# A change to a kernel

A Trainium2 kernel in raw Bass. Each change is traced through the code before it is run; then its result is given, and at the end why.

## The inputs

From the reference program:

~~~python
D_MODEL = 1024
BATCH = 1
SEQ = 1024
DEPTH = 1
DEC_BATCH = 1
DEC_SEQ = 32
PAST_LEN = 256
CHUNK = 64
Q_BLOCK = 128
EPS = 1e-6
DA_HEADS = 4
DA_DK = 64
DA_DV = 2 * DA_DK
DA_QK = DA_HEADS * 2 * DA_DK
DA_WIDTH = DA_HEADS * DA_DV
GLA_HEADS = 4
GLA_DK = 64
GLA_DV = 128
GLA_KW = GLA_HEADS * GLA_DK
GLA_VW = GLA_HEADS * GLA_DV
GLA_GATE_RANK = 16
GLA_TAU = 16.0
IN_SIZES = (DA_QK, DA_QK, DA_WIDTH, DA_WIDTH, GLA_KW, GLA_KW, GLA_VW, GLA_VW, GLA_GATE_RANK, 2 * D_MODEL)
D_IN = sum(IN_SIZES)
kernel_name = "hybrid_diffattn_gla_streaming_step"
_drawn_inputs = setup_inputs
def setup_inputs(seed: int = 0) -> dict:
    key = jax.random.key(seed)
    ks = jax.random.split(key, 20)
    f32 = jnp.float32
    nrm = lambda k, shape, s: (jax.random.normal(k, shape, f32) * s)
    return {
        "x_prompt": nrm(ks[0], (BATCH, SEQ, D_MODEL), 1.0),
        "x_sample": nrm(ks[1], (DEC_BATCH, DEC_SEQ, D_MODEL), 1.0),
        "cache_k": nrm(ks[2], (DEPTH, DEC_BATCH, PAST_LEN, DA_HEADS, 2, DA_DK), 1.0),
        "cache_v": nrm(ks[3], (DEPTH, DEC_BATCH, PAST_LEN, DA_HEADS, DA_DV), 1.0),
        "state_gla": nrm(ks[4], (DEPTH, DEC_BATCH, GLA_HEADS, GLA_DK, GLA_DV), 1.0),
        "norm_in_g": 1.0 + nrm(ks[5], (DEPTH, D_MODEL), 0.02),
        "w_in": nrm(ks[6], (DEPTH, D_MODEL, D_IN), D_MODEL ** -0.5),
        "w_alpha_up": nrm(ks[7], (DEPTH, GLA_GATE_RANK, GLA_KW), GLA_GATE_RANK ** -0.5),
        "b_alpha": nrm(ks[8], (DEPTH, GLA_KW), 0.1),
        "lambda_q1": nrm(ks[9], (DEPTH, DA_DK), 0.1),
        "lambda_k1": nrm(ks[10], (DEPTH, DA_DK), 0.1),
        "lambda_q2": nrm(ks[11], (DEPTH, DA_DK), 0.1),
        "lambda_k2": nrm(ks[12], (DEPTH, DA_DK), 0.1),
        "da_norm_g": 1.0 + nrm(ks[13], (DEPTH, DA_DV), 0.02),
        "gla_norm_g": 1.0 + nrm(ks[14], (DEPTH, GLA_DV), 0.02),
        "w_branch_a": nrm(ks[15], (DEPTH, DA_WIDTH, D_MODEL), DA_WIDTH ** -0.5),
        "w_branch_b": nrm(ks[16], (DEPTH, GLA_VW, D_MODEL), GLA_VW ** -0.5),
        "w_out": nrm(ks[17], (DEPTH, D_MODEL, D_MODEL), D_MODEL ** -0.5),
        "norm_final_g": 1.0 + nrm(ks[18], (D_MODEL,), 0.02),
    }
def setup_inputs(seed=0):
    import zlib
    import numpy as np
    out = dict(_drawn_inputs(seed))
    spreads = {}
    factors = {'lambda_q1': 31.112,
     'lambda_k1': 45.773,
     'lambda_k2': 31.752,
     'da_norm_g': 37.558,
     'gla_norm_g': 30.898,
     'norm_final_g': 8.416,
     'lambda_q2': 8.0}
    for name, (base, spread) in spreads.items():
        noise = np.random.default_rng([zlib.crc32(name.encode()), seed]).standard_normal(out[name].shape)
        drawn = base * np.exp(spread * noise) if base else spread * noise
        out[name] = __import__('jax').numpy.asarray(drawn.astype(out[name].dtype))
    for name, factor in factors.items():
        out[name] = (out[name] * factor).astype(out[name].dtype)
    return out
~~~

## The kernel

This version passes the check below. Parts that the changes do not touch are left out, as marked.

~~~python
from contextlib import ExitStack
import numpy as np
import concourse.bass as bass
from concourse import mybir
D = 1024
SEQ, DEC, PAST = 1024, 32, 256
T = SEQ + DEC
P = 128
KD_ = D // P
TT = SEQ // P
NTT = TT + 1
TH = T // 3
H = 4
DK, DV = 64, 128
GDK, GDV = 64, 128
RANK = 16
EPS = 1e-6
SCALE = DK ** -0.5
LAM_INIT = 0.8 - 0.6
NLEV = 7
KC = T + PAST
O_DQ, O_DK, O_DV, O_DG = 0, 512, 1024, 1536
O_GQ, O_GK, O_GV, O_GG = 2048, 2304, 2560, 3072
O_GA, O_MG = 3584, 3600
BIG = -1e30
MG_GLA = 4
MG_ATT = (2, 2, 2, 2)
OSC = 2.0 ** -40
OCLAMP = 2.0 ** 60
LAM_BOUND = 2.0 ** 110
OINF = 2.0 ** 48
def ntok(i):
    return P if i < TT else DEC
def levels(n):
    return [l for l in range(NLEV) if (64 >> l) < n]
def groups(nt):
    return [range(b, min(b + 4, nt)) for b in range(0, nt, 4)]
def key_tiles(i):
    if i < TT:
        return [(P * k, P, k) for k in range(i + 1)]
    return [(0, DEC, TT), (DEC, P, TT + 1), (DEC + P, P, TT + 2)]
def cols_of(i):
    return (0, P * (i + 1)) if i < TT else (SEQ, DEC + PAST)
def projection_tiles():
    order = [("ga", 0, O_GA), ("gk", 0, O_GK)]
    mg = 0
# ... lines 47 to 63 left out
def stage_list(tiles):
    at = {(k, i): t for t, (k, i, _) in enumerate(tiles)}
    stages = []
    later = []
    def whole(kind, i):
        for th in range(3):
            unit(kind, i, th)
    def flush():
        while later:
            stages.append(later.pop(0))
# ... lines 74 to 93 left out
    def fillers(units, steps):
        out, done = [], 0
        for n in range(steps):
            upto = len(units) * (n + 1) // steps
            out.append(units[done:upto])
            done = upto
        return out
# ... lines 101 to 104 left out
    mg = 0
# ... lines 106 to 131 left out
    def step(h, i, units):
        def ok(n):
            return 0 <= n < NTT
        gr = len(groups(len(key_tiles(i - 1)))) if ok(i - 1) else 0
        if ok(i):
            stages.append(("aS", h, i))
        if ok(i - 3):
            stages.append(("aN", h, i - 3))
        if ok(i - 2):
            stages.append(("aV", h, i - 2))
        if ok(i - 1):
            stages.append(("aX", h, i - 1, 0))
        for u in units:
            unit(*u)
        if ok(i - 3):
            stages.append(("aO", h, i - 3))
        if ok(i):
            stages.append(("aC", h, i))
        if gr == 2:
            stages.append(("aX", h, i - 1, 1))
        if ok(i - 2):
            stages.append(("aQ", h, i - 2))
    for h in range(H):
# ... lines 155 to 165 left out
        units = []
# ... lines 167 to 174 left out
        for i in range(NTT):
            step(h, i, fill[i])
            if i == 1:
                flush()
    for i in range(3):
        step(H - 1, NTT + i, [])
    return [s for s in stages if s != ("split", len(tiles))]
def hybrid_kernel(nc, a, o):
    F = mybir.dt.float32
    R = mybir.dt.float32r
    ALU = mybir.AluOpType
    ACT = mybir.ActivationFunctionType
    AX = mybir.AxisListType
    tiles = projection_tiles()
    stages = stage_list(tiles)
    NP_ = len(tiles)
    ft_tiles = [t for t, (k, _, _) in enumerate(tiles) if k not in ("ga", "gk", "gq")]
    ft_no = {t: n for n, t in enumerate(ft_tiles)}
    silu_no = {t: n for n, t in enumerate([t for t in ft_tiles if tiles[t][0] in ("gg", "dg")])}
    tok_no = {t: n for n, t in enumerate([t for t in ft_tiles if tiles[t][0] in ("gv", "dv", "dk")])}
    NFT = 2
    pt_before, po_before, at_before, n_pofree, n_gob, n_oa = {}, {}, {}, {}, {}, {}
    ft_at = {(k, i): t for t, (k, i, _) in enumerate(tiles)}
    n_pt = n_po = n_at = 0
    frees = {"pofree": 0, "gob": 0, "oa": 0}
    for st in stages:
        pt_before[st], po_before[st], at_before[st] = n_pt, n_po, n_at
        n_pofree[st], n_gob[st], n_oa[st] = frees["pofree"], frees["gob"], frees["oa"]
        if st[0] in ("gN", "aV"):
# ... lines 204 to 212 left out
    seen = [0] * NFT
    for t in ft_tiles:
        if tiles[t][0] == "mg":
            mg_slot_no[t] = seen[ft_no[t] % NFT]
            seen[ft_no[t] % NFT] += 1
    w_in = a["w_in"].rearrange("l (k p) n -> (l p) k n", p=P)
    w_ba = a["w_branch_a"].rearrange("l (k p) n -> (l p) k n", p=P)
    w_bb = a["w_branch_b"].rearrange("l (k p) n -> (l p) k n", p=P)
    w_o = a["w_out"].rearrange("l (k p) n -> (l p) k n", p=P)
    xp, xs = a["x_prompt"], a["x_sample"]
    def x_rows(i):
        return xp[0, P * i:P * (i + 1), :] if i < TT else xs[0, :, :]
    y_p, y_s, nk_p, nv_p, ng_p, nk_s, nv_s, ng_s = o
    tanh_dram = nc.dram_tensor("merge_tanh_scratch", (16, P, T), F, kind="Internal").ap()
    ob_dram = nc.dram_tensor("gla_branch_scratch", (P, H * T), F, kind="Internal").ap()
    ctx = ExitStack()
    with ctx:
        def sem(name):
            return ctx.enter_context(nc.semaphore(name))
        def keep(name, shape, dt=F):
            return ctx.enter_context(nc.sbuf_tensor(name, shape, dt))
# ... lines 234 to 239 left out
        raw = [keep(f"w_raw{s}", [P, KD_, P]) for s in range(2)]
        w_hi = [keep(f"w_hi{s}", [P, KD_, P], R) for s in range(2)]
        w_lo = [keep(f"w_lo{s}", [P, KD_, P], R) for s in range(2)]
        FT = [keep(f"feature_stage{s}", [P, T]) for s in range(NFT)]
        OAB = keep("branch_out", [P, H, T])
        stat = keep("stats", [P, 64])
        sm = keep("softmax_stats", [P, 4, 8])
        def region(build):
            inner = ExitStack()
            got = build(lambda name, shape, dt=F: inner.enter_context(nc.sbuf_tensor(name, shape, dt)))
            inner.close()
            return got
        def region_a(kind):
            inner = ExitStack()
            def al(name, shape, dt=R):
                return inner.enter_context(nc.sbuf_tensor(name, shape, dt))
            if kind == "x":
                got = (al("x_hi", [P, KD_, T]), al("x_lo", [P, KD_, T]))
            elif kind == "branches":
                got = (al("branches_hi", [P, KD_, T]), al("branches_lo", [P, KD_, T]))
            else:
                got = (al("w_out_hi", [P, KD_, D]), al("w_out_lo", [P, KD_, D]))
            return inner, got
        for kind in ("branches", "w_out"):
            inner, got = region_a(kind)
            if kind == "branches":
                BH, BL = got
            else:
                WOH, WOL = got
# ... lines 269 to 273 left out
        g = region(lambda al: dict(
            GK=al("gla_k", [P, T]), GQ=al("gla_q", [P, T]), GV=al("gla_v", [P, NTT, 2 * GDV]),
            GG=al("gla_gate", [P, 2, T]), GA=al("gate_rank", [RANK + 1, T]),
            LA=al("log_alpha", [P, NTT, 2 * P]), LW=al("log_alpha_work", [P, NTT * 2 * P]),
            WU=al("w_alpha", [RANK + 1, 2 * P]),
            LAH=al("log_alpha_hi", [P, P], R), LAL=al("log_alpha_lo", [P, P], R),
            GM=al("level_sums", [P, NLEV + 2, P], R),
            MK=al("level_masks", [P, NLEV, 64]),
            E=[al(f"decays{s}", [P, 8, P]) for s in range(2)], QE=[al(f"q_decayed{s}", [P, 8, P]) for s in range(2)],
            KDT=[al(f"k_to_end{s}", [P, P]) for s in range(2)], ML=al("level_scores", [P, 2, NLEV, 64]),
            KSQ=al("square_junk", [P, 2, GDV]), AT=al("gla_scores", [P, 2, P]), ON=al("gla_out", [P, 2, GDV]),
            S=al("state", [P, 2, GDV]), SS=al("state_sample", [P, 2, GDV])))
        t_ = region(lambda al: dict(
            QA=[al(f"q_split{m}", [P, T], R) for m in range(2)],
            KH=[al(f"k_hi{m}", [P, KC], R) for m in range(2)],
            KL=[al(f"k_lo{m}", [P, KC], R) for m in range(2)],
            VH=al("v_hi", [P, NTT + 2, DV], R), VL=al("v_lo", [P, NTT + 2, DV], R),
            TM=al("tokens_stage", [P, NTT, P]),
            CK=al("cache_k_stage", [P, 2, P]), CV=al("cache_v_stage", [P, 2, P]),
            GATE=[al(f"da_gate{s}", [P, T]) for s in range(2)],
            P0=[al(f"probs0_{s}", [P, SEQ]) for s in range(2)], P1=al("probs1", [P, SEQ]),
            AH=al("probsT_hi", [P, TT, P], R), AL=al("probsT_lo", [P, TT, P], R),
            OS=al("da_out", [P, DV]), OC=al("da_out_scaled", [P, DV]), ONA=al("da_out_normed", [P, DV]),
            MRF=al("mask_raw", [P, P + 64]), MR=al("chunk_mask", [P, P + 64], R)))
        GMF = g["LW"][:, 0:(NLEV + 2) * P].rearrange("p (l t) -> p l t", l=NLEV + 2)
        LW9 = g["LW"][:, :].rearrange("p (i f) -> p i f", i=NTT)
        MXH, MXL, TG, mixw = region(lambda al: (al("mixed_hi", [P, KD_, T], R), al("mixed_lo", [P, KD_, T], R),
                                            al("merge_tanh", [P, 2, T]),
                                            [al(f"mix_work{s}", [P, 2, TH]) for s in range(2)]))
        PJ = [ctx.enter_context(nc.psum_tensor(f"proj_bank{s}", [P, 512], F)) for s in range(2)]
        SC = ctx.enter_context(nc.psum_tensor("score_banks", [P, 4, 512], F))
        PT = ctx.enter_context(nc.psum_tensor("transpose_bank", [P, 512], F))
        PO = ctx.enter_context(nc.psum_tensor("out_bank", [P, 512], F))
# ... lines 307 to 317 left out
        s_raw = [sem(f"w_loaded{s}") for s in range(2)]
        s_whi = sem("w_hi_written")
        s_wlo = sem("w_lo_written")
        s_unit = sem("unit_done")
        s_uout = sem("unit_out")
        s_silu = sem("silu_done")
        s_mgst = [sem(f"merge_stored{s}") for s in range(NFT)]
# ... lines 325 to 350 left out
        s_tmst = sem("tokens_stage_stored")
# ... lines 352 to 356 left out
        s_vl = sem("v_lo_written")
# ... lines 358 to 363 left out
        s_ex = sem("probs_written")
# ... lines 365 to 371 left out
        s_oa = sem("da_branch_written")
        s_lam = sem("lambda_done")
        s_lame = sem("lambda_exp")
        s_bh = sem("branch_hi")
        s_bl = sem("branch_lo")
        s_obld = sem("gla_branch_loaded")
        s_tld = [sem(f"merge_tanh_loaded{s}") for s in range(2)]
        s_ab2 = sem("branch_products_done")
        s_mixa = sem("mix_a")
        s_mix = sem("mix_done")
        s_mxh = sem("mixed_hi_written")
        s_mxl = sem("mixed_lo_written")
# ... lines 384 to 386 left out
        s_xres = [sem(f"residual_loaded{s}") for s in range(3)]
# ... lines 388 to 395 left out
        NW = NP_ + KD_ + KD_
        GH, GHU = (lambda h: h % 2), (lambda h: h // 2)
        def psum3(bank, n, c):
            return bank[:, 0:n * c].rearrange("p (a b) -> p a b", a=n)
        OAB_flat = OAB[:, :, :].rearrange("p h t -> p (h t)")
        OAB_rows = [OAB_flat[:, D * s:D * (s + 1)] for s in range(3)]
        G_bc = OAB_flat[:, 3 * D:4 * D]
        gates = [[FT[b][:, :] for b in range(2)], [TG[:, b, :] for b in range(2)]]
        def load_gates(sp, f):
            for b in range(2):
                sp.dma_start(gates[f % 2][b], tanh_dram[KD_ * b + f, :, :]).then_inc(s_tld[f % 2], 16)
        def store_y(sp, i):
            sp.wait_ge(s_yo, i + 1)
            dst = y_p[0, P * i:P * (i + 1), :] if i < TT else y_s[0, :, :]
            sp.dma_start(dst, OAB_rows[i % 3][0:ntok(i), :]).then_inc(s_yst[i % 3], 16)
        def raw_ready(eng, w):
            n = sum(32 if NP_ <= v < NP_ + KD_ else 16 for v in range(w % 2, w + 1, 2))
            eng.wait_ge(s_raw[w % 2], n)
        def halves(w):
            if w < NP_ + KD_:
                return w_hi[w % 2][:, :, :], w_lo[w % 2][:, :, :]
            c0 = P * (w - NP_ - KD_)
            return WOH[:, :, c0:c0 + P], WOL[:, :, c0:c0 + P]
        def split_hi(w):
            raw_ready(act_, w)
            if w >= NP_ + KD_:
                act_.wait_ge(s_ab2, 3 * KD_)
            elif w >= NP_ + 2:
                act_.wait_ge(s_ab2, 3 * (w - NP_ - 1))
            elif w >= 2:
                act_.wait_ge(s_unit, 3 * (w - 1))
            nc.scalar.activation(halves(w)[0], raw[w % 2][:, :, :], ACT.Copy).then_inc(s_whi, 1)
        def split_lo(w):
            dve_.wait_ge(s_whi, w + 1)
            nc.vector.tensor_tensor(halves(w)[1], raw[w % 2][:, :, :], halves(w)[0].bitcast(F),
                                    ALU.subtract).then_inc(s_wlo, 1)
        def i_pass2(tk, i):
            return i >= (1 if tk in ("gk", "gq") else 2)
        def tok(i):
            return slice(P * i, P * i + ntok(i))
        def second(ap, l, n):
            half = 64 >> l
            return ap.rearrange("p (b two w) -> p b two w", two=2, w=half)[:, 0:n // (2 * half), 1, :]
        act_, dve_ = nc.scalar, nc.vector
        def evac_parts(i, gr):
            if i < TT:
                return [(P, gr[0], gr[-1] + 1)]
            return [(DEC, 0, 1), (P, 1, 3)]
        @block.sync
        def _(sp):
# ... lines 446 to 451 left out
            def load_w(w):
                if w >= 2:
                    sp.wait_ge(s_wlo, w - 1)
                dst = raw[w % 2]
                if w < NP_:
                    c0 = tiles[w][2]
                    sp.dma_start(dst[:, :, :], w_in[:, :, c0:c0 + P]).then_inc(s_raw[w % 2], 16)
                elif w < NP_ + KD_:
                    c0 = P * (w - NP_)
                    sp.dma_start(dst[:, 0:4, :], w_ba[:, :, c0:c0 + P]).then_inc(s_raw[w % 2], 16)
                    sp.dma_start(dst[:, 4:8, :], w_bb[:, :, c0:c0 + P]).then_inc(s_raw[w % 2], 16)
                else:
                    c0 = P * (w - NP_ - KD_)
                    sp.dma_start(dst[:, :, :], w_o[:, :, c0:c0 + P]).then_inc(s_raw[w % 2], 16)
            for i in range(NTT):
                if i >= 3:
                    sp.wait_ge(s_xt, 2 * (i - 2))
                sp.dma_start(rows[i % 3][0:ntok(i), :], x_rows(i)).then_inc(s_xload[i % 3], 16)
                if i == 2:
                    load_w(0)
# ... lines 472 to 477 left out
            for st in stages:
# ... lines 479 to 482 left out
                elif kind == "mgout":
                    t = st[1]
                    slot = ft_no[t] % NFT
                    sp.wait_ge(s_uout, 3 * (t + 1))
                    sp.dma_start(tanh_dram[tiles[t][1], :, :], FT[slot][:, :]).then_inc(s_mgst[slot], 16)
                elif kind == "gE" and st[2] == 0:
                    j = st[1]
# ... lines 490 to 502 left out
                elif kind == "obout":
                    sp.wait_ge(s_gob, 2 * NTT)
                    sp.wait_ge(s_sout, 128)
                    sp.dma_start(ob_dram, OAB[:, :, :].rearrange("p h t -> p (h t)")).then_inc(s_obst, 16)
                    sp.dma_start(t_["MRF"][:, :], a["c_chunk_mask"]).then_inc(s_mrld, 16)
                elif kind == "tokens" and st[2] == 2 and tiles[st[1]][0] != "gv":
# ... lines 509 to 514 left out
                    else:
                        dp_, ds_ = dp[0, 0, :, h, :].rearrange("(i p) d -> p i d", p=P), ds[0, 0, :, h, :]
                    sp.dma_start(dp_, t_["TM"][:, 0:TT, :]).then_inc(s_tmst, 16)
                    sp.dma_start(ds_, t_["TM"][0:DEC, TT, :]).then_inc(s_tmst, 16)
                elif kind == "qprep":
                    h = st[1]
                    if h == 0:
                        sp.wait_ge(s_obst, 16)
                    else:
                        sp.wait_ge(s_vl, h)
                        sp.wait_ge(s_ckh, 4 * h)
                    sp.dma_start(t_["CK"][:, :, :], a["cache_k"][0, 0, :, h, :, :]
# ... lines 527 to 529 left out
            for s in range(NFT):
                sp.wait_ge(s_mgst[s], 16 * seen[s])
            sp.wait_ge(s_oa, H * NTT)
            for f in range(2):
                load_gates(sp, f)
            sp.wait_ge(s_bl, 1)
            sp.dma_start(OAB_flat, ob_dram).then_inc(s_obld, 16)
            for f in range(KD_):
                load_w(NP_ + 1 + f)
                if f >= 2:
                    sp.wait_ge(s_mxl, 3 * (f - 1))
                    load_gates(sp, f)
            sp.wait_ge(s_bl, 2)
            sp.dma_start(G_bc, a["norm_final_g"].rearrange("(a n) -> a n", a=1)
                         .partition_broadcast(P)[:, 0, :]).then_inc(s_gfin, 16)
            for i in range(2):
                sp.dma_start(OAB_rows[i][0:ntok(i), :], x_rows(i)).then_inc(s_xres[i], 16)
            for f in range(1, KD_):
                load_w(NP_ + KD_ + f)
            for i in range(2, NTT):
                if i >= 3:
                    sp.wait_ge(s_yst[i % 3], 16 * (i // 3))
                sp.dma_start(OAB_rows[i % 3][0:ntok(i), :], x_rows(i)).then_inc(s_xres[i % 3], 16)
                store_y(sp, i - 2)
            store_y(sp, NTT - 2)
# ... lines 555 to 557 left out
            sp.wait_ge(s_sout, 128)
            sp.wait_ge(s_tmst, 32 * 2 * H)
        @block.scalar
        def _(act):
            def square_x(i):
                act.wait_ge(s_xload[i % 3], 16 * (i // 3 + 1))
                n = ntok(i)
                if i:
                    act.wait_ge(s_xss, i)
                nc.scalar.activation(FT[0][0:n, 0:D], rows[i % 3][0:n, :], ACT.Square,
                                     accum_out=stat[0:n, i:i + 1]).then_inc(s_xss, 1)
# ... lines 569 to 580 left out
            for st in stages:
# ... lines 582 to 628 left out
                elif kind == "la":
                    LW = LW9
# ... lines 631 to 665 left out
                elif kind == "gE":
# ... lines 667 to 675 left out
                    if k + 1 < 2 * NTT:
                        j2, c2 = divmod(k + 1, NTT)
                        n2 = ntok(c2)
                        nc.scalar.activation(g["LAH"][0:n2, :], g["LA"][0:n2, c2, P * j2:P * j2 + P],
                                             ACT.Copy).then_inc(s_lahi, 1)
                elif kind == "gO":
                    n = ntok(st[2])
# ... lines 683 to 688 left out
                elif kind == "qprep":
# ... lines 690 to 695 left out
                    else:
                        act.wait_ge(s_mrld, 16)
                        nc.scalar.activation(t_["MR"][:, :], t_["MRF"][:, :], ACT.Copy).then_inc(s_mr, 1)
                    for m in range(2):
                        q = slice(64 * m, 64 * m + 64)
                        nc.scalar.activation(t_["QA"][m][q, :], x[q, :], ACT.Copy).then_inc(s_qh, 1)
                elif kind == "kprep":
                    h = st[1]
# ... lines 704 to 706 left out
                    for m in range(2):
                        for r in range(2):
                            nc.scalar.activation(t_["KH"][m][64 * r:64 * r + 64, 0:T],
                                                 x[64 * m:64 * m + 64, :], ACT.Copy).then_inc(s_kh, 1)
                elif kind == "cache":
                    h = st[1]
# ... lines 713 to 726 left out
                elif kind == "aS":
# ... lines 728 to 735 left out
                    for m in range(2):
                        act.wait_ge(s_nb, 2 * s + m + 1)
                        pm = t_["P0"][s % 2] if m == 0 else t_["P1"]
                        nc.scalar.activation(pm[0:n, 0:nk],
                                             SC[0:n, 2 * m:2 * m + 2, :].rearrange("p b c -> p (b c)")[:, 0:nk],
                                             ACT.Exp, bias=sm[0:n, s % 4, 2 + m:3 + m], scale=SCALE,
                                             accum_out=sm[0:n, s % 4, 4 + m:5 + m]).then_inc(s_ex, 1)
                elif kind == "aX":
                    h, i, q = st[1], st[2], st[3]
# ... lines 745 to 761 left out
            split_hi(NP_)
            act.wait_ge(s_unit, 3 * NP_)
            act.wait_ge(s_oa, H * NTT)
            for h in range(H):
                nc.scalar.activation(BH[:, h, :], OAB[:, h, :], ACT.Copy).then_inc(s_bh, 1)
            act.wait_ge(s_obld, 16)
            for h in range(H):
                nc.scalar.activation(BH[:, H + h, :], OAB[:, h, :], ACT.Copy).then_inc(s_bh, 1)
            for f in range(KD_):
                if f + 1 < KD_:
                    split_hi(NP_ + f + 1)
                for th in range(3):
                    v = 3 * f + th
                    act.wait_ge(s_mix, v + 1)
                    nc.scalar.activation(MXH[:, f, TH * th:TH * (th + 1)], mixw[v % 2][:, 0, :],
                                         ACT.Copy).then_inc(s_mxh, 1)
            for w in range(NP_ + KD_, NW):
                split_hi(w)
# ... lines 780 to 815 left out
        def _(dve):
            chain = [0]
            def link(ins):
                chain[0] += 1
                ins.then_inc(s_dwork, 1)
                dve.wait_ge(s_dwork, chain[0])
# ... lines 822 to 854 left out
            for st in stages:
# ... lines 856 to 866 left out
                elif kind == "la":
                    LA, LW = g["LA"], LW9
# ... lines 869 to 891 left out
                elif kind == "gE":
# ... lines 893 to 895 left out
                    E = g["E"][k % 2]
# ... lines 897 to 911 left out
                elif kind == "gL":
# ... lines 913 to 915 left out
                    L = slice(ls[0], NLEV)
                    ML, AT = g["ML"], g["AT"]
# ... lines 918 to 942 left out
                elif kind == "gO":
# ... lines 944 to 948 left out
                    S = g["S"] if c < TT else g["SS"]
# ... lines 950 to 968 left out
                elif kind == "qprep":
# ... lines 970 to 998 left out
                elif kind == "vprep":
                    h = st[1]
                    dve.wait_ge(s_vh, 3 * (h + 1))
                    V = t_["VH"], t_["VL"], t_["TM"]
# ... lines 1003 to 1069 left out
                elif kind == "aO":
# ... lines 1071 to 1075 left out
                    nc.vector.scalar_tensor_tensor(out=OAB[:, h, tok(i)], in0=PO[:, 0:n], scalar=norm_g[:, 2:3],
                                                   in1=t_["GATE"][h % 2][:, tok(i)],
                                                   op0=ALU.mult, op1=ALU.mult).then_inc(s_oa, 1)
            split_lo(NP_)
            for e in range(2):
                for h in range(H):
                    dve.wait_ge(s_bh, H * e + h + 1)
                    last = nc.vector.tensor_tensor(BL[:, H * e + h, :], OAB[:, h, :],
                                                   BH[:, H * e + h, :].bitcast(F), ALU.subtract)
                last.then_inc(s_bl, 1)
            def mixed_lo(v):
                f, th = divmod(v, 3)
                cols = slice(TH * th, TH * (th + 1))
                dve.wait_ge(s_mxh, v + 1)
                nc.vector.tensor_tensor(MXL[:, f, cols], mixw[v % 2][:, 0, :], MXH[:, f, cols].bitcast(F),
                                        ALU.subtract).then_inc(s_mxl, 1)
            for f in range(KD_):
                if f + 1 < KD_:
                    split_lo(NP_ + f + 1)
                for th in range(3):
                    v = 3 * f + th
                    cols = slice(TH * th, TH * (th + 1))
                    dve.wait_ge(s_ab2, v + 1)
                    if v >= 2:
                        dve.wait_ge(s_mxl, v - 1)
                    dve.wait_ge(s_tld[f % 2], 32 * (f // 2 + 1))
                    for b in range(2):
                        last = nc.vector.scalar_tensor_tensor(
                            out=mixw[v % 2][:, b, :], in0=gates[f % 2][b][:, cols], scalar=1.0,
                            in1=SC[:, 2 * (v % 2) + b, 0:TH], op0=ALU.add, op1=ALU.mult)
                    last.then_inc(s_mixa, 1)
                    dve.wait_ge(s_mixa, v + 1)
                    nc.vector.tensor_tensor(mixw[v % 2][:, 0, :], mixw[v % 2][:, 0, :], mixw[v % 2][:, 1, :],
                                            ALU.add).then_inc(s_mix, 1)
# ... lines 1110 to 1112 left out
            for w in range(NP_ + KD_, NW):
                split_lo(w)
            def final(i):
                n = ntok(i)
                r = OAB_rows[i % 3][0:n, :]
                dve.wait_ge(s_yrs, i + 1)
                nc.vector.scalar_tensor_tensor(out=r, in0=r, scalar=stat[0:n, 34:35], in1=G_bc[0:n, :],
                                               op0=ALU.mult, op1=ALU.mult).then_inc(s_yo, 1)
            dve.wait_ge(s_gfin, 16)
            for i in range(NTT):
                n = ntok(i)
                dve.wait_ge(s_xres[i % 3], 16 * (i // 3 + 1))
                for e in range(2):
                    y = 2 * i + e
# ... lines 1127 to 1137 left out
        def _(pe):
            def three(out, wh, wl, xh, xl, first, last):
                nc.tensor.matmul(out, wh, xh, start=first, stop=False)
                nc.tensor.matmul(out, wh, xl, start=False, stop=False)
                return nc.tensor.matmul(out, wl, xh, start=False, stop=last)
            pe.wait_ge(s_const, 16 * 8)
# ... lines 1144 to 1155 left out
            for st in stages:
                kind = st[0]
                pt, po = pt_before[st], po_before[st]
                def take_pt(n=0):
                    if pt + n:
                        pe.wait_ge(s_ptfree, pt + n)
                def take_po():
                    if n_pofree[st]:
                        pe.wait_ge(s_pofree, n_pofree[st])
                    if n_gob[st]:
                        pe.wait_ge(s_gob, n_gob[st])
                    if n_oa[st]:
                        pe.wait_ge(s_oa, n_oa[st])
                if kind == "unit":
                    t, th = st[1], st[2]
# ... lines 1171 to 1173 left out
                    if th == 0:
                        pe.wait_ge(s_wlo, t + 1)
                    if u >= 2:
                        pe.wait_ge(s_uout, u - 1)
                    for k in range(KD_):
                        last = three(bank, w_hi[t % 2][:, k, :], w_lo[t % 2][:, k, :],
                                     XH[:, k, cols], XL[:, k, cols], k == 0, k == KD_ - 1)
                    last.then_inc(s_unit, 1)
                elif kind == "la":
                    t = ft_at["ga", 0]
# ... lines 1184 to 1234 left out
                elif kind == "gO":
# ... lines 1236 to 1239 left out
                    S = g["S"] if c < TT else g["SS"]
# ... lines 1241 to 1306 left out
                elif kind == "aV":
                    h, i = st[1], st[2]
                    n = ntok(i)
                    kt = key_tiles(i)
                    pe.wait_ge(s_ptfree, pt_before["aX", h, i, len(groups(len(kt))) - 1] + 1)
                    if i == 0:
                        pe.wait_ge(s_vl, h + 1)
                    take_po()
                    for e, (_, w, vt) in enumerate(kt):
# ... lines 1316 to 1324 left out
            for f in range(KD_):
                w = NP_ + f
                pe.wait_ge(s_wlo, w + 1)
                for th in range(3):
                    v = 3 * f + th
                    cols = slice(TH * th, TH * (th + 1))
                    if v >= 2:
                        pe.wait_ge(s_mixa, v - 1)
                    for b in range(2):
                        pe.wait_ge(s_bl, b + 1)
                        for k in range(H):
                            last = three(SC[:, 2 * (v % 2) + b, 0:TH], w_hi[w % 2][:, H * b + k, :],
                                         w_lo[w % 2][:, H * b + k, :], BH[:, H * b + k, cols],
                                         BL[:, H * b + k, cols], k == 0, k == H - 1)
                    last.then_inc(s_ab2, 1)
            pe.wait_ge(s_wlo, NW)
            pe.wait_ge(s_mxl, 3 * KD_)
            for i in range(NTT):
                n = ntok(i)
                for e in range(2):
# ... lines 1345 to 1347 left out
                    cc = slice(512 * e, 512 * (e + 1))
                    for k in range(KD_):
                        last = three(SC[0:n, y % 4, :], MXH[:, k, tok(i)], MXL[:, k, tok(i)],
                                     WOH[:, k, cc], WOL[:, k, cc], k == 0, k == KD_ - 1)
                    last.then_inc(s_y, 1)
_INS = ["x_prompt", "x_sample", "cache_k", "cache_v", "state_gla", "norm_in_g", "w_in", "w_alpha_up", "b_alpha",
        "lambda_q1", "lambda_k1", "lambda_q2", "lambda_k2", "da_norm_g", "gla_norm_g",
        "w_branch_a", "w_branch_b", "w_out", "norm_final_g"]
_OUTS = [(1, SEQ, D), (1, DEC, D), (1, 1, SEQ, H, 2, DK), (1, 1, SEQ, H, DV), (1, 1, H, GDK, GDV),
# ... lines 1357 to 1373 left out
def kernel(**inputs):
    import concourse.bacc as _bacc
    from concourse.bass_utils import run_bass_kernel_spmd as _run
    nc = _bacc.Bacc("TRN2", target_bir_lowering=False, num_devices=1)
    arrays, aps = {}, {}
    for name, arr in [(n, np.ascontiguousarray(inputs[n])) for n in _INS] + list(constants().items()):
        arrays[f"in_{name}"] = arr
        aps[name] = nc.dram_tensor(f"in_{name}", arr.shape, mybir.dt.from_np(arr.dtype), kind="ExternalInput").ap()
    outs = [nc.dram_tensor(f"out_{i}", s, mybir.dt.float32, kind="ExternalOutput").ap() for i, s in enumerate(_OUTS)]
    hybrid_kernel(nc, aps, outs)
    r = _run(nc, [arrays], core_ids=[0])
    return tuple(r.results[0][f"out_{i}"] for i in range(len(_OUTS)))
~~~

## The check

Each version is built for the chip and then run in the instruction-level simulator with its race detector on. The run must end, and the outputs must be finite and agree with the reference within bounds. A version can fail by a data race, a semaphore race, a deadlock, NaN or inf, wrong values, a read of memory that it has not written, or a refusal by the build. The simulator fills memory that was never written with NaN and refuses most reads of bytes that still belong to an earlier tile.

## Change 1, to the kernel above

~~~diff
--- before.py
+++ after.py
@@ -18,6 +18,7 @@
 SCALE = DK ** -0.5
 LAM_INIT = 0.8 - 0.6
 NLEV = 7
+NBS = 2 * H - 1 + 3
 KC = T + PAST
 O_DQ, O_DK, O_DV, O_DG = 0, 512, 1024, 1536
 O_GQ, O_GK, O_GV, O_GG = 2048, 2304, 2560, 3072
@@ -173,12 +174,27 @@
         mg += more
         fill = fillers(units, NTT)
         for i in range(NTT):
+            if h == H - 1 and i == NTT - 2:
+                stages.append(("bload", 0))
+                stages.append(("bload", 1))
             step(h, i, fill[i])
             if i == 1:
                 flush()
-    for i in range(3):
+    stages.append(("bload", 2))
+    stages.append(("split", len(tiles) + 1))
+    for i, (pieces, units) in enumerate(((4, 0), (3, 0), (2, 1))):
+        for _ in range(pieces):
+            stages.append(("bsplit", sum(s[0] == "bsplit" for s in stages)))
+            if stages[-1][1] == 0:
+                stages.append(("bload", 3))
+        if units:
+            stages.append(("merge", 0))
         step(H - 1, NTT + i, [])
-    return [s for s in stages if s != ("split", len(tiles))]
+    stages.append(("bsplit", NBS - 1))
+    return stages
+def branch_pieces():
+    out = [(1, h, 0, T, None) for h in range(H)] + [(0, h, 0, T, 0) for h in range(H - 1)]
+    return out + [(0, H - 1, TH * th, TH * (th + 1), -(-TH * (th + 1) // P)) for th in range(3)]
 def hybrid_kernel(nc, a, o):
     F = mybir.dt.float32
     R = mybir.dt.float32r
@@ -316,6 +332,7 @@
         s_xh = sem("x_hi_written")
         s_xl = sem("x_lo_written")
         s_raw = [sem(f"w_loaded{s}") for s in range(2)]
+        s_raw_o = sem("w_out_loaded")
         s_whi = sem("w_hi_written")
         s_wlo = sem("w_lo_written")
         s_unit = sem("unit_done")
@@ -393,8 +410,9 @@
         s_yo = sem("y_written")
         s_yst = [sem(f"y_stored{s}") for s in range(3)]
         block = ctx.enter_context(nc.Block())
-        NW = NP_ + KD_ + KD_
-        GH, GHU = (lambda h: h % 2), (lambda h: h // 2)
+        NM = NP_ + KD_
+        NW = NM + KD_
+        pieces = branch_pieces()
         def psum3(bank, n, c):
             return bank[:, 0:n * c].rearrange("p (a b) -> p a b", a=n)
         OAB_flat = OAB[:, :, :].rearrange("p h t -> p (h t)")
@@ -408,26 +426,34 @@
             sp.wait_ge(s_yo, i + 1)
             dst = y_p[0, P * i:P * (i + 1), :] if i < TT else y_s[0, :, :]
             sp.dma_start(dst, OAB_rows[i % 3][0:ntok(i), :]).then_inc(s_yst[i % 3], 16)
+        def raw_slot(w):
+            c = w - NM
+            if 2 <= c < 6:
+                return OAB_flat[:, D * (c - 2):D * (c - 1)].rearrange("p (k n) -> p k n", k=KD_)
+            return raw[w % 2][:, :, :]
         def raw_ready(eng, w):
-            n = sum(32 if NP_ <= v < NP_ + KD_ else 16 for v in range(w % 2, w + 1, 2))
-            eng.wait_ge(s_raw[w % 2], n)
+            if 2 <= w - NM < 6:
+                eng.wait_ge(s_raw_o, 16 * (w - NM - 1))
+            else:
+                ring = [v for v in range(w % 2, w + 1, 2) if not 2 <= v - NM < 6]
+                eng.wait_ge(s_raw[w % 2], sum(32 if NP_ <= v < NM else 16 for v in ring))
         def halves(w):
-            if w < NP_ + KD_:
+            if w < NM:
                 return w_hi[w % 2][:, :, :], w_lo[w % 2][:, :, :]
-            c0 = P * (w - NP_ - KD_)
+            c0 = P * (w - NM)
             return WOH[:, :, c0:c0 + P], WOL[:, :, c0:c0 + P]
         def split_hi(w):
             raw_ready(act_, w)
-            if w >= NP_ + KD_:
+            if w >= NM:
                 act_.wait_ge(s_ab2, 3 * KD_)
             elif w >= NP_ + 2:
                 act_.wait_ge(s_ab2, 3 * (w - NP_ - 1))
             elif w >= 2:
                 act_.wait_ge(s_unit, 3 * (w - 1))
-            nc.scalar.activation(halves(w)[0], raw[w % 2][:, :, :], ACT.Copy).then_inc(s_whi, 1)
+            nc.scalar.activation(halves(w)[0], raw_slot(w), ACT.Copy).then_inc(s_whi, 1)
         def split_lo(w):
             dve_.wait_ge(s_whi, w + 1)
-            nc.vector.tensor_tensor(halves(w)[1], raw[w % 2][:, :, :], halves(w)[0].bitcast(F),
+            nc.vector.tensor_tensor(halves(w)[1], raw_slot(w), halves(w)[0].bitcast(F),
                                     ALU.subtract).then_inc(s_wlo, 1)
         def i_pass2(tk, i):
             return i >= (1 if tk in ("gk", "gq") else 2)
@@ -437,6 +463,12 @@
             half = 64 >> l
             return ap.rearrange("p (b two w) -> p b two w", two=2, w=half)[:, 0:n // (2 * half), 1, :]
         act_, dve_ = nc.scalar, nc.vector
+        mg_last = FT[ft_no[ft_at["mg", 14]] % NFT]
+        TMF = t_["TM"][:, :, :].rearrange("p i f -> p (i f)")[:, 0:T]
+        OBX = [TMF, t_["GATE"][0][:, :], mg_last[:, :], TMF]
+        def piece_of(n):
+            b, h, t0, t1, _ = pieces[n]
+            return (slice(None), H * b + h, slice(t0, t1)), (OBX[h] if b else OAB[:, h, t0:t1])
         def evac_parts(i, gr):
             if i < TT:
                 return [(P, gr[0], gr[-1] + 1)]
@@ -450,19 +482,23 @@
             sp.dma_start(norm_g[:, 0:1], a["da_norm_g"].rearrange("l p -> p l")).then_inc(s_const, 16)
             sp.dma_start(norm_g[:, 1:2], a["gla_norm_g"].rearrange("l p -> p l")).then_inc(s_const, 16)
             def load_w(w):
+                dst = raw_slot(w)
+                if 2 <= w - NM < 6:
+                    c0 = P * (w - NM)
+                    sp.dma_start(dst, w_o[:, :, c0:c0 + P]).then_inc(s_raw_o, 16)
+                    return
                 if w >= 2:
-                    sp.wait_ge(s_wlo, w - 1)
-                dst = raw[w % 2]
+                    sp.wait_ge(s_wlo, w - 5 if w >= NM + 6 else w - 1)
                 if w < NP_:
                     c0 = tiles[w][2]
-                    sp.dma_start(dst[:, :, :], w_in[:, :, c0:c0 + P]).then_inc(s_raw[w % 2], 16)
-                elif w < NP_ + KD_:
+                    sp.dma_start(dst, w_in[:, :, c0:c0 + P]).then_inc(s_raw[w % 2], 16)
+                elif w < NM:
                     c0 = P * (w - NP_)
                     sp.dma_start(dst[:, 0:4, :], w_ba[:, :, c0:c0 + P]).then_inc(s_raw[w % 2], 16)
                     sp.dma_start(dst[:, 4:8, :], w_bb[:, :, c0:c0 + P]).then_inc(s_raw[w % 2], 16)
                 else:
-                    c0 = P * (w - NP_ - KD_)
-                    sp.dma_start(dst[:, :, :], w_o[:, :, c0:c0 + P]).then_inc(s_raw[w % 2], 16)
+                    c0 = P * (w - NM)
+                    sp.dma_start(dst, w_o[:, :, c0:c0 + P]).then_inc(s_raw[w % 2], 16)
             for i in range(NTT):
                 if i >= 3:
                     sp.wait_ge(s_xt, 2 * (i - 2))
@@ -516,6 +552,18 @@
                         dp_, ds_ = dp[0, 0, :, h, :].rearrange("(i p) d -> p i d", p=P), ds[0, 0, :, h, :]
                     sp.dma_start(dp_, t_["TM"][:, 0:TT, :]).then_inc(s_tmst, 16)
                     sp.dma_start(ds_, t_["TM"][0:DEC, TT, :]).then_inc(s_tmst, 16)
+                elif kind == "bload":
+                    k = st[1]
+                    if k == 0:
+                        sp.wait_ge(s_vl, H)
+                        sp.wait_ge(s_tmst, 32 * 2 * H)
+                    elif k == 1:
+                        sp.wait_ge(s_oa, (H - 1) * NTT)
+                    elif k == 2:
+                        sp.wait_ge(s_mgst[ft_no[ft_at["mg", 14]] % NFT], 16 * seen[ft_no[ft_at["mg", 14]] % NFT])
+                    else:
+                        sp.wait_ge(s_bl, 1)
+                    sp.dma_start(OBX[k], ob_dram[:, T * k:T * (k + 1)]).then_inc(s_obld, 16)
                 elif kind == "qprep":
                     h = st[1]
                     if h == 0:
@@ -529,23 +577,27 @@
                                  .rearrange("(i p) d -> p i d", p=P)).then_inc(s_cvld, 16)
             for s in range(NFT):
                 sp.wait_ge(s_mgst[s], 16 * seen[s])
+            sp.wait_ge(s_bl, 3)
+            load_gates(sp, 0)
             sp.wait_ge(s_oa, H * NTT)
-            for f in range(2):
+            load_gates(sp, 1)
+            load_w(NP_ + 3)
+            sp.wait_ge(s_bl, NBS)
+            for c in range(2, 6):
+                load_w(NM + c)
+            for f in range(2, KD_):
+                sp.wait_ge(s_mxl, 3 * (f - 1))
                 load_gates(sp, f)
-            sp.wait_ge(s_bl, 1)
-            sp.dma_start(OAB_flat, ob_dram).then_inc(s_obld, 16)
-            for f in range(KD_):
-                load_w(NP_ + 1 + f)
-                if f >= 2:
-                    sp.wait_ge(s_mxl, 3 * (f - 1))
-                    load_gates(sp, f)
-            sp.wait_ge(s_bl, 2)
+                load_w(NP_ + 2 + f)
+            load_w(NM + 6)
+            load_w(NM + 7)
+            for i in range(3):
+                sp.wait_ge(s_wlo, NM + 3 + i)
+                if i < 2:
+                    sp.dma_start(OAB_rows[i][0:ntok(i), :], x_rows(i)).then_inc(s_xres[i], 16)
+            sp.wait_ge(s_wlo, NM + 6)
             sp.dma_start(G_bc, a["norm_final_g"].rearrange("(a n) -> a n", a=1)
                          .partition_broadcast(P)[:, 0, :]).then_inc(s_gfin, 16)
-            for i in range(2):
-                sp.dma_start(OAB_rows[i][0:ntok(i), :], x_rows(i)).then_inc(s_xres[i], 16)
-            for f in range(1, KD_):
-                load_w(NP_ + KD_ + f)
             for i in range(2, NTT):
                 if i >= 3:
                     sp.wait_ge(s_yst[i % 3], 16 * (i // 3))
@@ -686,6 +738,15 @@
                     for e in range(2):
                         nc.scalar.activation(g["KSQ"][0:n, e, :], PO[0:n, GDV * e:GDV * (e + 1)], ACT.Square,
                                              accum_out=stat[0:n, 42 + e:43 + e]).then_inc(s_gss, 1)
+                elif kind == "bsplit":
+                    n = st[1]
+                    act.wait_ge(s_unit, 3 * NP_)
+                    if n < H:
+                        act.wait_ge(s_obld, 16 * (n + 1))
+                    else:
+                        act.wait_ge(s_oa, (H - 1) * NTT + pieces[n][4])
+                    dst, src = piece_of(n)
+                    nc.scalar.activation(BH[dst], src, ACT.Copy).then_inc(s_bh, 1)
                 elif kind == "qprep":
                     h = st[1]
                     t = ft_at["dq", h]
@@ -759,23 +820,15 @@
                     act.wait_ge(s_oc, NTT * h + i + 1)
                     nc.scalar.activation(t_["OC"][0:n, :], t_["OC"][0:n, :], ACT.Square,
                                          accum_out=stat[0:n, 58:59]).then_inc(s_oss, 1)
-            split_hi(NP_)
-            act.wait_ge(s_unit, 3 * NP_)
-            act.wait_ge(s_oa, H * NTT)
-            for h in range(H):
-                nc.scalar.activation(BH[:, h, :], OAB[:, h, :], ACT.Copy).then_inc(s_bh, 1)
-            act.wait_ge(s_obld, 16)
-            for h in range(H):
-                nc.scalar.activation(BH[:, H + h, :], OAB[:, h, :], ACT.Copy).then_inc(s_bh, 1)
             for f in range(KD_):
-                if f + 1 < KD_:
+                if 1 <= f < KD_ - 1:
                     split_hi(NP_ + f + 1)
                 for th in range(3):
                     v = 3 * f + th
                     act.wait_ge(s_mix, v + 1)
                     nc.scalar.activation(MXH[:, f, TH * th:TH * (th + 1)], mixw[v % 2][:, 0, :],
                                          ACT.Copy).then_inc(s_mxh, 1)
-            for w in range(NP_ + KD_, NW):
+            for w in range(NM, NW):
                 split_hi(w)
             for i in range(NTT):
                 n = ntok(i)
@@ -966,6 +1019,11 @@
                     nc.vector.scalar_tensor_tensor(out=OAB[:, 2 * j:2 * j + 2, tok(c)], in0=psum3(PO, 2, n),
                                                    scalar=norm_g[:, 3:4], in1=g["GG"][:, :, tok(c)],
                                                    op0=ALU.mult, op1=ALU.mult).then_inc(s_gob, 1)
+                elif kind == "bsplit":
+                    n = st[1]
+                    dve.wait_ge(s_bh, n + 1)
+                    dst, src = piece_of(n)
+                    nc.vector.tensor_tensor(BL[dst], src, BH[dst].bitcast(F), ALU.subtract).then_inc(s_bl, 1)
                 elif kind == "qprep":
                     h = st[1]
                     t = ft_at["dq", h]
@@ -1076,13 +1134,6 @@
                     nc.vector.scalar_tensor_tensor(out=OAB[:, h, tok(i)], in0=PO[:, 0:n], scalar=norm_g[:, 2:3],
                                                    in1=t_["GATE"][h % 2][:, tok(i)],
                                                    op0=ALU.mult, op1=ALU.mult).then_inc(s_oa, 1)
-            split_lo(NP_)
-            for e in range(2):
-                for h in range(H):
-                    dve.wait_ge(s_bh, H * e + h + 1)
-                    last = nc.vector.tensor_tensor(BL[:, H * e + h, :], OAB[:, h, :],
-                                                   BH[:, H * e + h, :].bitcast(F), ALU.subtract)
-                last.then_inc(s_bl, 1)
             def mixed_lo(v):
                 f, th = divmod(v, 3)
                 cols = slice(TH * th, TH * (th + 1))
@@ -1090,7 +1141,7 @@
                 nc.vector.tensor_tensor(MXL[:, f, cols], mixw[v % 2][:, 0, :], MXH[:, f, cols].bitcast(F),
                                         ALU.subtract).then_inc(s_mxl, 1)
             for f in range(KD_):
-                if f + 1 < KD_:
+                if 1 <= f < KD_ - 1:
                     split_lo(NP_ + f + 1)
                 for th in range(3):
                     v = 3 * f + th
@@ -1110,7 +1161,7 @@
                     if v:
                         mixed_lo(v - 1)
             mixed_lo(3 * KD_ - 1)
-            for w in range(NP_ + KD_, NW):
+            for w in range(NM, NW):
                 split_lo(w)
             def final(i):
                 n = ntok(i)
@@ -1140,6 +1191,23 @@
                 nc.tensor.matmul(out, wh, xh, start=first, stop=False)
                 nc.tensor.matmul(out, wh, xl, start=False, stop=False)
                 return nc.tensor.matmul(out, wl, xh, start=False, stop=last)
+            def merge(v):
+                f, th = divmod(v, 3)
+                w = NP_ + f
+                cols = slice(TH * th, TH * (th + 1))
+                pe.wait_ge(s_wlo, w + 1)
+                if v < 2:
+                    pe.wait_ge(s_ex, 2 * H * NTT)
+                else:
+                    pe.wait_ge(s_mixa, v - 1)
+                for b in (1, 0):
+                    for k in range(H):
+                        if v < 3:
+                            pe.wait_ge(s_bl, k + 1 if b else H + k + 1 + (th if k == H - 1 else 0))
+                        last = three(SC[:, 2 * (v % 2) + b, 0:TH], w_hi[w % 2][:, H * b + k, :],
+                                     w_lo[w % 2][:, H * b + k, :], BH[:, H * b + k, cols],
+                                     BL[:, H * b + k, cols], k == 0, k == H - 1)
+                last.then_inc(s_ab2, 1)
             pe.wait_ge(s_const, 16 * 8)
             for i in range(NTT):
                 n = ntok(i)
@@ -1179,6 +1247,8 @@
                         last = three(bank, w_hi[t % 2][:, k, :], w_lo[t % 2][:, k, :],
                                      XH[:, k, cols], XL[:, k, cols], k == 0, k == KD_ - 1)
                     last.then_inc(s_unit, 1)
+                elif kind == "merge":
+                    merge(st[1])
                 elif kind == "la":
                     t = ft_at["ga", 0]
                     pe.wait_ge(s_uout, 3 * (t + 1))
@@ -1322,22 +1392,8 @@
                     pe.wait_ge(s_ona, s + 1)
                     take_po()
                     nc.tensor.transpose(PO[:, 0:n], t_["ONA"][0:n, :], ident[0:n, 0:n]).then_inc(s_pofull, 1)
-            for f in range(KD_):
-                w = NP_ + f
-                pe.wait_ge(s_wlo, w + 1)
-                for th in range(3):
-                    v = 3 * f + th
-                    cols = slice(TH * th, TH * (th + 1))
-                    if v >= 2:
-                        pe.wait_ge(s_mixa, v - 1)
-                    for b in range(2):
-                        pe.wait_ge(s_bl, b + 1)
-                        for k in range(H):
-                            last = three(SC[:, 2 * (v % 2) + b, 0:TH], w_hi[w % 2][:, H * b + k, :],
-                                         w_lo[w % 2][:, H * b + k, :], BH[:, H * b + k, cols],
-                                         BL[:, H * b + k, cols], k == 0, k == H - 1)
-                    last.then_inc(s_ab2, 1)
-            pe.wait_ge(s_wlo, NW)
+            for v in range(1, 3 * KD_):
+                merge(v)
             pe.wait_ge(s_mxl, 3 * KD_)
             for i in range(NTT):
                 n = ntok(i)
@@ -1345,10 +1401,14 @@
                     y = 2 * i + e
                     if y >= 4:
                         pe.wait_ge(s_y2, y - 3)
-                    cc = slice(512 * e, 512 * (e + 1))
-                    for k in range(KD_):
-                        last = three(SC[0:n, y % 4, :], MXH[:, k, tok(i)], MXL[:, k, tok(i)],
-                                     WOH[:, k, cc], WOL[:, k, cc], k == 0, k == KD_ - 1)
+                    width = 512 if i else 256
+                    for c in range(0, 512, width):
+                        if i == 0:
+                            pe.wait_ge(s_wlo, NM + (512 * e + c + width) // P)
+                        cc = slice(512 * e + c, 512 * e + c + width)
+                        for k in range(KD_):
+                            last = three(SC[0:n, y % 4, c:c + width], MXH[:, k, tok(i)], MXL[:, k, tok(i)],
+                                         WOH[:, k, cc], WOL[:, k, cc], k == 0, k == KD_ - 1)
                     last.then_inc(s_y, 1)
 _INS = ["x_prompt", "x_sample", "cache_k", "cache_v", "state_gla", "norm_in_g", "w_in", "w_alpha_up", "b_alpha",
         "lambda_q1", "lambda_k1", "lambda_q2", "lambda_k2", "da_norm_g", "gla_norm_g",
~~~

### Trace

1. Hunks in order.
- Constant `NBS = 2 * H - 1 + 3` = 10.
- `stage_list`: adds `bload`, `bsplit` and `merge` stages, keeps the `("split", len(tiles))` stage and adds `("split", len(tiles) + 1)`.
- `branch_pieces()`: ten pieces.
- Semaphore `s_raw_o`, then `NM`, `raw_slot`, `raw_ready`, `halves`, `split_hi` and `split_lo`: chunks NM+2..NM+5 of w_out stage in `OAB_flat`.
- `OBX`, `piece_of`: GLA heads load into `TM`, `GATE[0]`, one `FT` slot, then `TM` again.
- SP: `load_w`, `bload` on `s_obld`, new tail order.
- ACT and DVE: `bsplit` stages replace the tail copies; two splits leave the tail.
- PE: `merge(v)` on `SC`; the final products of tile 0 become 256 wide.

2. Pieces. n = 0..3 are GLA heads (b=1), 4..6 are heads 0..2 of the attention branch, 7..9 are thirds of head 3 ending at 352, 704 and 1056, with limits 3, 6 and 9 tokens tiles. Stages put pieces 0..3 before step 9, 4..6 before step 10, 7 and 8 before `merge 0` and step 11, and piece 9 last. Does piece 8 wait for something later in its own queue? It needs `s_oa` ≥ 27+6 = 33; steps 9 and 10 carry `aO` for tiles 6 and 7, so 35 is reachable. Piece 9 needs 36, and `aO` 8 is in step 11, ahead of it. No cycle.

3. `merge(0)`: `pe.wait_ge(s_bl, ...)` asks for 1..4 with b=1, then 5, 6, 7 and 8 with b=0. Pieces 0..7 supply 8. For v=1 the last wait is 9, for v=2 it is 10. All come from DVE before its tail. `SC` reuse: `pe.wait_ge(s_ex, 2 * H * NTT)` = 72, the total of two exponentials per attention tile, so every Exp read is over; the row maxima precede those via `s_nb`. Banks 0..3 are free, and from v=2 on `s_mixa` orders reuse.

4. Weight ring. The partly omitted SP stage handler must supply NP_+1 and NP_+2. Formerly the tail began with `load_w(NP_ + 1 + f)`, so stages loaded up to NP_; two more split stages fit two more loads, though those lines are left out. ACT split NP_+1 waits `s_unit` 3*NP_, which frees `w_hi` of tile NP_-1. Tail splits run f=1..6, giving NP_+2..NP_+7. SP loads NP_+3, then f=2..7 gives NP_+4..NM+1, then NM+6 and NM+7. `w - 5` for NM+6 is NM+1, the completed split of chunk NM, the preceding user of that raw slot; NM+7 asks NM+2. These counts close.

5. Does the new memory collide? Regions start together. In `t_`: QA, KH, KL, VH and VL take 8448+10496+10496+5632+5632 = 40704 bytes; TM is 40704..45312, GATE[0] 47360..51584, P1 64000..68096, AH and AL up to 76288. In the mixing region TG is 67584..76032. `load_gates(sp, 1)` writes TG after `s_oa` 36, with piece 3 possibly still reading TM; the ranges are disjoint, and P1, AH and AL are finished by then. MXL reaches TM only from f=1, whose products follow `s_bl` 10. This closes.

6. Sources of `OBX`. TM is refilled after `s_vl` 4 and `s_tmst` 256, so all stores and V splits are done. GATE[0] belongs to heads 0 and 2, and `s_oa` 27 covers head 2. The FT slot waits for all its `s_mgst` stores. `load_gates(sp, 0)` overwrites FT after `s_bl` 3, which ends piece 2. Refilling TM with head 3 waits `s_bl` 1, ending piece 0. `ob_dram` was completed by `s_obst` at the first `qprep`. BH and BL overlay x: ACT waits `s_unit` 3*NP_ first. Overwriting is ordered.

7. Are the arrivals ordered as well? SP: `sp.dma_start(OBX[k], ob_dram[...]).then_inc(s_obld, 16)`, one semaphore for four transfers. `bload` 0 waits `s_vl` and `s_tmst`; `bload` 1 waits only `s_oa` ≥ 27; `bload` 2 waits only `s_mgst`. None waits for `s_obld`, and nothing between 0 and 1 depends on transfer 0 having landed. ACT piece 0: `act.wait_ge(s_obld, 16 * (n + 1))` = 16, then it reads TMF.

8. Trip n=0: transfers 0 and 1 may both be flying, and transfer 2 may join. The Trainium skill's DMA page says a transfer's 16 is counted by up to 16 engines finishing independently, and that two transfers in flight sharing a semaphore let a count pass before the first has landed. With eight increments from transfer 0 and eight from transfer 1, the wait for 16 is met with part of TMF still old. Does the SP queue order them? The same page says two transfers on one queue are not ordered in completion. So the increments of `bload` 1 can meet the wait meant for `bload` 0. Trip n=1 (32) has the same shape: transfer 2, and transfer 3 once `s_bl` ≥ 1, can contribute. Trip n=3 waits 64, the full total, and is sound.

9. Is this different from what the original did with semaphores? The old `s_obld` had one transfer and a wait of 16. Elsewhere transfers in flight take per-slot semaphores: `s_xload[i % 3]`, `s_xres[i % 3]`, `s_yst[i % 3]`, `s_tld[f % 2]`. Shared ones are awaited at totals, such as `s_const` 128 and `s_sout` 128. A partial wait over concurrent transfers is new here.

10. `s_raw_o`: `for c in range(2, 6): load_w(NM + c)` returns early from `load_w` with no wait, so four 16-increments are launched together. ACT's `raw_ready` waits 16, 32, 48 and 64 for chunks NM+2..NM+5. By the count alone the first three could be met by a mixture. In time the loads are far ahead of their splits, but do waits order them? Between issue and ACT's wait no instruction waits for all four on `s_raw_o`, but ACT first waits on `s_raw` for loads that SP issues after them, NP_+4 to NM+1. The counts look like those of `s_obld`, but there no such later loads are awaited first.

11. Tail reuse of `OAB_flat`. Chunks 2..5 occupy columns 0..4095 after `s_bl` 10, so ACT and DVE have finished reading it. Row loads into slots 0 and 1 wait `s_wlo` NM+3 and NM+4, and slot 2 waits NM+5; `G_bc` waits NM+6. Each follows the DVE read of its chunk. Final products of tile 0 use two sequential 256-column groups in one bank; the second `start` clears bits of a finished group only, and waits NM+2, NM+4, NM+6 and NM+8 match the columns. This closes.

12. Weighing. Stage order, counts, overlays and bank reuse close on the printed lines. What remains is `s_obld`: waits at intermediate multiples of 16 while several transfers increment the same semaphore. The structure is present on every schedule, even if simulated completions happen to arrive in order. The forecast is a semaphore race, first at the ACT wait of piece 0; the remaining doubt is whether the detector treats transfers of one queue as ordered.

Verdict before the run: it fails with a semaphore race (chance of passing: 30 in 100).

### Result

The version failed with a semaphore race.

~~~text
SemaphoreRace: Activation (I-1744) waits for semaphore $175 gla_branch_loaded >= 16, which can be met by SP (I-265) (incremented it to 16) and also by SP (I-267) (incremented it to 32): on hardware the wait may pass after either.
~~~

## Trying a fix

Steps 7 and 8 found this: Activation I-1744 is piece 0 awaiting `s_obld` 16, while SP I-265 and I-267, likely `bload` 0 and 1, count to 16 and 32. The fix gives each transfer its own semaphore, and does the same for `s_raw_o`.

~~~diff
--- before.py
+++ after.py
@@ -333,5 +333,5 @@
         s_xl = sem("x_lo_written")
         s_raw = [sem(f"w_loaded{s}") for s in range(2)]
-        s_raw_o = sem("w_out_loaded")
+        s_raw_o = [sem(f"w_out_loaded{c}") for c in range(4)]
         s_whi = sem("w_hi_written")
         s_wlo = sem("w_lo_written")
@@ -392,5 +392,5 @@
         s_bh = sem("branch_hi")
         s_bl = sem("branch_lo")
-        s_obld = sem("gla_branch_loaded")
+        s_obld = [sem(f"gla_branch_loaded{k}") for k in range(H)]
         s_tld = [sem(f"merge_tanh_loaded{s}") for s in range(2)]
         s_ab2 = sem("branch_products_done")
@@ -434,5 +434,5 @@
         def raw_ready(eng, w):
             if 2 <= w - NM < 6:
-                eng.wait_ge(s_raw_o, 16 * (w - NM - 1))
+                eng.wait_ge(s_raw_o[w - NM - 2], 16)
             else:
                 ring = [v for v in range(w % 2, w + 1, 2) if not 2 <= v - NM < 6]
@@ -486,5 +486,5 @@
                 if 2 <= w - NM < 6:
                     c0 = P * (w - NM)
-                    sp.dma_start(dst, w_o[:, :, c0:c0 + P]).then_inc(s_raw_o, 16)
+                    sp.dma_start(dst, w_o[:, :, c0:c0 + P]).then_inc(s_raw_o[w - NM - 2], 16)
                     return
                 if w >= 2:
@@ -564,5 +564,5 @@
                     else:
                         sp.wait_ge(s_bl, 1)
-                    sp.dma_start(OBX[k], ob_dram[:, T * k:T * (k + 1)]).then_inc(s_obld, 16)
+                    sp.dma_start(OBX[k], ob_dram[:, T * k:T * (k + 1)]).then_inc(s_obld[k], 16)
                 elif kind == "qprep":
                     h = st[1]
@@ -743,5 +743,5 @@
                     act.wait_ge(s_unit, 3 * NP_)
                     if n < H:
-                        act.wait_ge(s_obld, 16 * (n + 1))
+                        act.wait_ge(s_obld[n], 16)
                     else:
                         act.wait_ge(s_oa, (H - 1) * NTT + pieces[n][4])
~~~

Each of the eight semaphores now receives one transfer of 16 and its wait asks for exactly 16, so no other transfer can meet it. Six semaphores are added; `gla_branch_loaded` stood at 175 and the printed ones after it leave room below 256. The order of issue is unchanged, so no new cycle arises. The remaining risk is a second fault in the overlays or in the left-out handling of the two added `split` stages. Chance of passing: 84 in 100.

The patched version passed the check.

The run confirms that the patched version, which was not run on a chip, meets no race, deadlock or wrong value in the check. The patch cures the fault: each of the eight waits now has a single transfer behind it. It gives up no overlap and no part of the change, only six more semaphores. The `s_raw_o` half was not tested alone, so its need is not proven by a run.

## Why change 1 failed

The Trainium skill's DMA page decides the case: up to 16 engines finish independently, so two transfers in flight on one semaphore can fill a count before the first has landed. On a chip, piece 0 could thus read stale bytes of `TMF`. Before the change `s_obld` had one load and one wait of 16, so no second increment existed. The w_out chunks used the `s_raw` ring, where `load_w` waited for the split of the slot's previous chunk.

The trace in hindsight. Steps 7 and 8 decided it, and both hold. Step 5 erred harmlessly in letting piece 3 still read `TM` at `s_oa` 36: DVE runs `bsplit` 3 before step 9, and the `aO` that brings `s_oa` to 36 is in step 11, so piece 3 has ended by then. Recounted: ten pieces, `s_ex` 72, `t_` offsets 40704 to 76288, piece 8's `s_oa` 33, and tile 0 waits NM+2, NM+4, NM+6 and NM+8. Step 4 rested on left-out SP lines for the loads of NP_+1 and NP_+2. The result settles step 12's doubt: the checker did not take two transfers issued by SP as ordered. Step 10's case, `s_raw_o` awaited at 16, 32 and 48, was not reported in the failing run; the patched version lacks it.

To carry over. When several DMA transfers increment one semaphore, check each wait below the total. Every transfer that the wait does not count, and that the waiting engine does not already know to have landed, must be ordered after the wait has passed, or after the increments that the wait counts. If one is ordered after neither, the count does not show which transfer landed.
